# A change to a kernel

A Trainium2 kernel in Tile. Each change is traced through the code before it is run; then its result is given, and at the end why.

## The inputs

From the reference program:

~~~python
D_MODEL = 1024
BATCH = 1
SEQ = 2048
DEPTH = 1
DEC_BATCH = 1
DEC_SEQ = 32
PAST_LEN = 512
CHUNK = 64
WINDOW = 128
WIN_CHUNKS = WINDOW // CHUNK
BAND = (WIN_CHUNKS + 1) * CHUNK
HEAD_DIM = 64
ATTN_WIDTH = D_MODEL // 2
N_Q_HEADS = ATTN_WIDTH // HEAD_DIM
N_KV_HEADS = 2
GROUP = N_Q_HEADS // N_KV_HEADS
GLA_WIDTH = D_MODEL - ATTN_WIDTH
GLA_HEADS = 4
GLA_DV = GLA_WIDTH // GLA_HEADS
GLA_DK = GLA_DV // 2
GLA_LOWRANK = 16
GLA_TAU = 16.0
D_FF = 4 * D_MODEL
EPS = 1e-6
IN_SIZES = (N_Q_HEADS * HEAD_DIM,
            N_KV_HEADS * HEAD_DIM,
            N_KV_HEADS * HEAD_DIM,
            GLA_HEADS * GLA_DK,
            GLA_HEADS * GLA_DK,
            GLA_HEADS * GLA_DV,
            GLA_WIDTH,
            GLA_LOWRANK)
N_IN = sum(IN_SIZES)
IN_SPLITS = [sum(IN_SIZES[:i + 1]) for i in range(len(IN_SIZES) - 1)]
kernel_name = "hybrid_swa_sink_gla_stream_step"
_drawn_inputs = setup_inputs
def setup_inputs(seed: int = 0) -> dict:
    key = jax.random.key(seed)
    ks = jax.random.split(key, 20)
    f32 = jnp.float32
    nrm = lambda k, shape, s=1.0: jax.random.normal(k, shape, f32) * s
    return {
        "x_prompt": nrm(ks[0], (BATCH, SEQ, D_MODEL)),
        "x_sample": nrm(ks[1], (DEC_BATCH, DEC_SEQ, D_MODEL)),
        "cache_k": nrm(ks[2], (DEPTH, DEC_BATCH, WINDOW, N_KV_HEADS, HEAD_DIM)),
        "cache_v": nrm(ks[3], (DEPTH, DEC_BATCH, WINDOW, N_KV_HEADS, HEAD_DIM)),
        "state_gla": nrm(ks[4], (DEPTH, DEC_BATCH, GLA_HEADS, GLA_DK, GLA_DV)),
        "g_mix": 1.0 + nrm(ks[5], (DEPTH, D_MODEL), 0.02),
        "w_in": nrm(ks[6], (DEPTH, D_MODEL, N_IN), D_MODEL ** -0.5),
        "w_alpha": nrm(ks[7], (DEPTH, GLA_LOWRANK, GLA_HEADS * GLA_DK), GLA_LOWRANK ** -0.5),
        "b_alpha": nrm(ks[8], (DEPTH, GLA_HEADS * GLA_DK), 0.1),
        "g_q": 1.0 + nrm(ks[9], (DEPTH, HEAD_DIM), 0.02),
        "g_k": 1.0 + nrm(ks[10], (DEPTH, HEAD_DIM), 0.02),
        "sinks": nrm(ks[11], (DEPTH, N_Q_HEADS), 0.5),
        "g_gla_out": 1.0 + nrm(ks[12], (DEPTH, GLA_DV), 0.02),
        "w_out": nrm(ks[13], (DEPTH, D_MODEL, D_MODEL), D_MODEL ** -0.5),
        "g_ffn": 1.0 + nrm(ks[14], (DEPTH, D_MODEL), 0.02),
        "w_up": nrm(ks[15], (DEPTH, D_MODEL, D_FF), D_MODEL ** -0.5),
        "w_down": nrm(ks[16], (DEPTH, D_FF, D_MODEL), D_FF ** -0.5),
    }
def setup_inputs(seed=0):
    import zlib
    import numpy as np
    out = dict(_drawn_inputs(seed))
    spreads = {}
    factors = {'g_q': 199.083, 'sinks': 200.0, 'g_gla_out': 60.176, 'g_ffn': 9.937}
    for name, (base, spread) in spreads.items():
        noise = np.random.default_rng([zlib.crc32(name.encode()), seed]).standard_normal(out[name].shape)
        drawn = base * np.exp(spread * noise) if base else spread * noise
        out[name] = __import__('jax').numpy.asarray(drawn.astype(out[name].dtype))
    for name, factor in factors.items():
        out[name] = (out[name] * factor).astype(out[name].dtype)
    return out
~~~

## The kernel

This version passes the check below. Parts that the changes do not touch are left out, as marked.

~~~python
from contextlib import ExitStack
import numpy as np
import concourse.bass as bass
import concourse.tile as tile
from concourse import mybir
from concourse._compat import with_exitstack
F32 = mybir.dt.float32
F32R = mybir.dt.float32r
I32 = mybir.dt.int32
AF = mybir.ActivationFunctionType
ALU = mybir.AluOpType
AX = mybir.AxisListType
PSUM = bass.MemoryType.PSUM
DRAM = bass.MemoryType.DRAM
NOSYNC = mybir.DependencyInfo(mybir.DependencyClass.NoSync, mybir.DependencyReason.DATA)
P = 128
# ... lines 17 to 19 left out
NS = 32
EPS = 1e-6
LEVELS = (64, 32, 16, 8, 4, 2, 1)
class Builder:
    def __init__(self, ctx, tc, a, o, nt=NT, ffn=True):
# ... lines 25 to 27 left out
        self.V, self.S, self.G, self.T, self.Q = nc.vector, nc.scalar, nc.gpsimd, nc.tensor, nc.sync
# ... lines 29 to 36 left out
        tiles = list(range(nt)) + [nt]
# ... lines 38 to 48 left out
    def rows(self, t):
        return NS if t == self.nt else P
# ... lines 51 to 64 left out
        return self.psm.tile([P, 512], F32, tag="mm", name=name)
    def ps_s(self, name):
        return self.pss.tile([P, 512], F32, tag="s2", name=name)
# ... lines 68 to 72 left out
    def mm(self, out, lhsT, rhs, start, stop):
        n = 1
        for d in rhs.shape[1:]:
            n *= d
        m = 1
        for d in lhsT.shape[1:]:
            m *= d
        if rhs.dtype == F32R:
            ns = max(n / 2.4 + 2.5, 0.835 * m)
        else:
            ns = 4 * n / 2.4 + 5
            if m <= 64:
                ns /= 2
        self._pe(self.T.matmul(out, lhsT, rhs, start=start, stop=stop), ns)
    def tr(self, out, in_):
        r = in_.shape[0]
        self._pe(self.T.transpose(out=out, in_=in_, identity=self.ident[:r, :r]), 109)
    def table(self, *args, **kw):
        ins = self.S.activation(*args, **kw)
        if self.last_table is not None:
            self.tc.add_manual_dep(ins.ins, self.last_table.ins.name, NOSYNC, reason="table order")
        self.last_table = ins
    def spawn(self, gen, delay=0):
        task = [self.clock + delay, self.seq, gen]
        self.seq += 1
        self.tasks.append(task)
        return task
# ... lines 100 to 129 left out
        V = self.V
# ... lines 131 to 134 left out
        V.tensor_scalar(out=yi, in0=ms.bitcast(I32), scalar1=1, scalar2=None, op0=ALU.logical_shift_right)
        V.tensor_scalar(out=yi, in0=yi, scalar1=-1, scalar2=0x5F3759DF, op0=ALU.mult, op1=ALU.add)
        for _ in range(3):
# ... lines 138 to 141 left out
    def rms(self, xt, sq, r, name):
        ss = self.small.tile([P, 1], F32, tag="ss", name=f"ss_{name}")[:r]
        self.S.activation(sq[:r], xt[:r], AF.Square, accum_out=ss)
        self.V.tensor_scalar(out=ss, in0=ss, scalar1=1.0 / D, scalar2=EPS, op0=ALU.mult, op1=ALU.add)
        return self.rsqrt(ss, r, 1, name)
    def split_weight(self, src, hi, lo, hi_eng="act", lo_eng="pool", parts=1):
        k, c = src.shape[1], src.shape[2]
        tile_ = self.io_tile("stage")[:, : k * c].rearrange("p (k c) -> p k c", k=k)
# ... lines 150 to 159 left out
    def cols_pair(self, w, c0, name, engs=(("act", "pool"), ("act", "pool")), k0=0, nk=KB):
# ... lines 161 to 166 left out
    def wide_pairs(self, w, c0, name, engs=(("act", "pool"), ("act", "pool")), parts=range(2)):
        return [self.cols_pair(w, c0, f"{name}{j}", engs, 4 * j, 4) for j in parts]
    def rows_pair(self, w, k0, name, engs=(("act", "pool"), ("act", "pool"))):
# ... lines 170 to 174 left out
    def attention_phase(self):
        tc, a, V, S, G, Q = self.tc, self.a, self.V, self.S, self.G, self.Q
        nt = self.nt
        w_in = a["w_in"].rearrange("(k p) n -> p k n", p=P)
        with ExitStack() as ctx:
            wx = ctx.enter_context(tc.tile_pool(name="wx1a", bufs=1))
            wk = ctx.enter_context(tc.tile_pool(name="wk1a", bufs=2))
# ... lines 182 to 192 left out
            def front(t, xT=None):
# ... lines 194 to 201 left out
                h, l, off = nT[t]
# ... lines 203 to 217 left out
            def store(t):
                r = self.rows(t)
                h, l, off = nT[t]
# ... lines 221 to 253 left out
            def token_gemm(ps, t, w):
                h, l, off = nT[t]
                ts = slice(off, off + self.rows(t))
                self.gemm_wide(ps, lambda kb: h[:, kb, ts], lambda kb: l[:, kb, ts], w)
            def project_q(t):
                r = self.rows(t)
                rs = self.rstd[:r, t : t + 1]
                qk = wk.tile([P, 5, 2, 64], F32, tag="qk", name=f"qk_{t}", bufs=3)
                sq = self.io_tile(f"sq_{t}")[:, :640].rearrange("p (j v d) -> p j v d", j=5, v=2)
# ... lines 263 to 268 left out
            def project_kv(t, qk, sq):
                r = self.rows(t)
                rs = self.rstd[:r, t : t + 1]
                ps = self.ps_m(f"zkv_{t}")[:r, :272]
                token_gemm(ps, t, [[x[:, 4 * j : 4 * j + 4, :] for x in wkv] for j in range(2)])
                pk = ps[:, 0:P].rearrange("p (v d) -> p v d", v=2)
# ... lines 275 to 280 left out
                ss = self.small.tile([P, 10], F32, tag="ssqk", name=f"ssqk_{t}")[:r]
# ... lines 282 to 311 left out
            def transposed_qk(t, qk, kn, ca):
# ... lines 313 to 316 left out
                pk = self.ps_s(f"kTp_{t}")
# ... lines 318 to 323 left out
            def attend_sample(qk, kn, v, ca):
                ck = wk.tile([P, P], F32, tag="ck", name="ck", bufs=1)
                cv = wk.tile([P, P], F32, tag="cv", name="cv", bufs=1)
# ... lines 327 to 330 left out
                pt, pk = transposed_qk(nt, qk, kn, ca)
# ... lines 332 to 336 left out
                pk = self.ps_s("ckT")[:, :P]
# ... lines 338 to 344 left out
                for kvh in range(2):
                    hp = slice(kvh * 64, kvh * 64 + 64)
# ... lines 347 to 357 left out
                pa = self.ps_s("pa_s").rearrange("p (v m) -> p v m", v=4)
# ... lines 359 to 368 left out
                for kvh in range(2):
                    cs, us = slice(kvh * 64, kvh * 64 + 64), slice(kvh * P, kvh * P + P)
# ... lines 371 to 375 left out
            def attend(t, qk, kn, v, ca):
                yield 8500
                pt, pk = transposed_qk(t, qk, kn, ca)
# ... lines 379 to 384 left out
                for ch in range(2):
                    for kvh in range(2):
                        hp, cs = slice(kvh * 64, kvh * 64 + 64), slice(kvh * 64, kvh * 64 + 64)
# ... lines 388 to 398 left out
                for ch in range(2):
                    if t == 0:
                        parts.append([(vb[:, 0], 0, 64)] if ch == 0 else [(v, 0, P)])
                        k0 = P
                    elif ch == 0:
                        parts.append([(st[t - 1][1], 0, P), (vb[:, 0], P, 64)])
                        k0 = 0
                    else:
                        parts.append([(v, 64, P), (st[t - 1][2][:, 1], 0, 64)])
                        k0 = 64
                    n = sum(p[2] for p in parts[ch])
                    Pt = wk.tile([P, 4, 192], F32, tag="P", name=f"P_{t}_{ch}", bufs=4)
                    Pc.append(Pt)
                    sps = [self.ps_s(f"S_{t}_{ch}_{kvh}").rearrange("p (j k) -> p j k", j=2)[:, :, :n] for kvh in range(2)]
                    for jp in range(2):
                        for kvh in range(2):
                            hp = slice(kvh * 64, kvh * 64 + 64)
                            self.mm(
                                sps[kvh][:, jp], qT[hp, ch, 2 * jp : 2 * jp + 2, :].rearrange("p j t -> p (j t)"),
                                kW[hp, k0 : k0 + n], True, True,
                            )
                    for kvh in range(2):
                        sp = sps[kvh]
                        us = slice(2 * kvh, 2 * kvh + 2)
                        V.reduce_max(mx[:, ch, us], sp, axis=AX.X)
                        V.scalar_tensor_tensor(
                            out=negm[:, ch, us], in0=mx[:, ch, us], scalar=-0.125, in1=nsnk[:, us], op0=ALU.mult, op1=ALU.min
                        )
                        for jp in range(2):
                            u = 2 * kvh + jp
                            S.activation(
                                Pt[:, u, :n], sp[:, jp], AF.Exp, bias=negm[:, ch, u : u + 1], scale=0.125,
                                accum_out=rsum[:, ch, u : u + 1],
                            )
                    rd = softmax_tail(rsum[:, ch], negm[:, ch], snk, 4, f"{t}_{ch}")
                    Pb = wk.tile([P, 2, 2, 64], F32, tag="Pb", name=f"Pb_{t}_{ch}", bufs=4)
                    Pbs.append(Pb)
                    for _, a0, m in parts[ch]:
                        src, rb = Pt[:, :, a0 : a0 + m], rd.unsqueeze(2).broadcast_to([P, 4, m])
                        dst = src if m == P else Pb.rearrange("p jp v k -> p v jp k")
                        if m == 64:
                            src, rb = (x.rearrange("p (v jp) k -> p v jp k", v=2) for x in (src, rb))
                        (G if ch == 0 else V).tensor_tensor(out=dst, in0=src, in1=rb, op=ALU.mult)
                    yield 3000
                yield 2000
                o = self.ps_s(f"O_{t}").rearrange("p (j t) -> p j t", j=4)
                for ch in range(2):
                    ops = []
                    for vt, a0, m in parts[ch]:
                        pp = self.ps_s(f"pT_{t}_{ch}_{m}")
                        if m == P:
                            for u in range(4):
                                self.tr(pp[:, u * P : (u + 1) * P], Pc[ch][:, u, a0 : a0 + m])
                            pT = wk.tile([P, 512], F32, tag="pA", name=f"pS_{t}_{ch}_{m}")
                        else:
                            for jp in range(2):
                                self.tr(pp[:, jp * P : (jp + 1) * P], Pbs[ch][:, jp].rearrange("p v k -> p (v k)"))
                            pT = wk.tile([P, 256], F32, tag="pB", name=f"pS_{t}_{ch}_{m}")
                        S.activation(pT, pp[:, : 4 * m], AF.Copy)
                        ops.append((vt, m, pT))
                    yield 3500
                    tc_ = slice(ch * 64, ch * 64 + 64)
                    last = len(ops) - 1
                    for i, (vt, m, pT) in enumerate(ops):
                        if m == 64:
                            self.mm(o[:, :, tc_], vt, pT, i == 0, i == last)
                            continue
                        for kvh in range(2):
                            cs = slice(kvh * 64, kvh * 64 + 64)
                            self.mm(o[cs, :, tc_], vt[:, cs], pT[:, kvh * 256 : (kvh + 1) * 256], i == 0, i == last)
                aT = self.mid.tile([P, 4, P], F32, tag="mo", name=f"aT_{t}", bufs=2)
                S.activation(aT, o, AF.Copy)
                Q.dma_start(self.mixT[t][:, 0:4, :], aT)
            VB = [c.tile([P, 2, P], F32, tag=f"VB{i}", name=f"VB{i}") for i in range(4)]
            for x in VB:
                G.memset(x, 0.0)
            z = {}
            for i, t in enumerate(order):
# ... lines 477 to 491 left out
                self.spawn(attend_sample(*z.pop(t)) if t == nt else attend(t, *z.pop(t)))
# ... lines 493 to 501 left out
            self.dec0 = self.spawn(self.decay(0))
            self.gla_toks = {0: self.gla_tokens(0, self.halves[0])}
            (nh, nl), N, _ = self.gla_toks[0]
            self.head0 = [
                self.gla_cols(w, p, f"z{x}_0_{p}", lambda kb: nh[:, kb, :N], lambda kb: nl[:, kb, :N], N)
                for w, p, x in ((self.wqg, 0, "q"), (self.wqg, 1, "q"), (self.wkg, 0, "k"))
# ... lines 508 to 510 left out
    def load_gla_consts(self):
        a, c, Q, V = self.a, self.mid, self.Q, self.V
        ct = lambda shape, name, dt=F32: c.tile(shape, dt, tag=name, name=name, bufs=1)
        masks, d0 = ct([P, 7, 32], "masks", I32), ct([P, 288], "d0")
        wal, bal = ct([16, 256], "wal"), self.bal
        one, ones = ct([P, 1], "one"), ct([P, 2], "ones")
        with self.tc.issue_after(self.weights_in):
            Q.dma_start(wal, a["w_alpha"])
            Q.dma_start(d0, a["resets"])
            Q.dma_start(masks, a["masks"])
        V.memset(one, 1.0)
        V.memset(ones, 0.0)
        V.memset(ones[:64, 0:1], 1.0)
        V.memset(ones[64:, 1:2], 1.0)
        self.gla_consts = masks, d0, wal, bal, one, ones
    def prepare_gla(self, part):
        w_in = self.a["w_in"].rearrange("(k p) n -> p k n", p=P)
        if part == 0:
            self.wqg = self.cols_pair(w_in, 768, "wqg", self.GLA_ENG)
            self.wkg = self.cols_pair(w_in, 1024, "wkg", self.GLA_ENG)
            self.wvg = self.wide_pairs(w_in, 1280, "wvg", self.GLA_ENG, (0,))
        else:
            self.wvg += self.wide_pairs(w_in, 1280, "wvg", self.GLA_ENG, (1,))
    def gla_tokens(self, h, tiles):
        pair = self.tok_pair(f"nTb_{h}", 288)
        rb = self.mid.tile([P, 288], F32, tag="rb", name=f"rb_{h}")
        off = 0
        for t in tiles:
            r = self.rows(t)
            for x, src in zip(pair, self.nTd[t]):
                self.Q.dma_start(x[:, :, off : off + r].bitcast(F32), src)
            self.Q.dma_start(rb[:, off : off + r], self.rsd[t].rearrange("r o -> o r").broadcast_to([P, r]))
            off += r
        return pair, off, rb
    def gla_cols(self, wt, p, name, rh, rl, N):
        ps = self.ps_m(name)[:, :N]
        cols = slice(p * P, (p + 1) * P)
        self.gemm(ps, lambda kb: wt[0][:, kb, cols], lambda kb: wt[1][:, kb, cols], rh, rl)
        return ps
    def decay(self, h, tail=None):
        V, S, Q = self.V, self.S, self.Q
        _, d0, wal, bal, one, _ = self.gla_consts
        tiles = self.halves[h]
        N = sum(self.rows(t) for t in tiles)
        resets = d0 if h == 0 else d0[:, NS:]
        tmp = self.io_tile(f"la_{h}")
        la, ca = tmp[:, :576].rearrange("p (q t) -> p q t", q=2), tmp[:16, 576:864]
        off = 0
        for t in tiles:
            Q.dma_start(ca[:, off : off + self.rows(t)], self.cad[t])
            off += self.rows(t)
        yield 5000 + 4000 * (h == 0)
        cc = self.cc[h] = self.mid.tile([P, 2, 288], F32, tag="cc", name=f"cc_{h}")
        for p in range(2):
            ps = self.ps_s(f"la_{h}_{p}")[:, :N]
            self.mm(ps, wal[:, p * P : (p + 1) * P], ca[:, :N], True, True)
            S.activation(la[:, p, :N], ps, AF.Abs, bias=bal[:, p : p + 1])
            V.tensor_scalar(out=cc[:, p, :N], in0=ps, scalar1=bal[:, p : p + 1], scalar2=0.0, op0=ALU.add, op1=ALU.min)
        self.table(la[:, :, :N], la[:, :, :N], AF.Exp, scale=-1.0)
        self.table(la[:, :, :N], la[:, :, :N], AF.Ln, bias=one)
        if tail:
            tail(h)
        V.tensor_tensor(out=la[:, :, :N], in0=cc[:, :, :N], in1=la[:, :, :N], op=ALU.subtract)
        for p in range(2):
            V.tensor_tensor_scan(
                out=cc[:, p, :N], data0=resets, data1=la[:, p, :N], initial=0.0, op0=ALU.mult, op1=ALU.add
            )
    def gla_phase(self):
        tc, a, V, S, G, Q = self.tc, self.a, self.V, self.S, self.G, self.Q
        nt = self.nt
        with ExitStack() as ctx:
            wk = ctx.enter_context(tc.tile_pool(name="wk1b", bufs=2))
            c = ctx.enter_context(tc.tile_pool(name="c1b", bufs=1))
            masks, d0, wal, bal, one, ones = self.gla_consts
            ggla = c.tile([P, P], F32, tag="ggla", name="ggla")
# ... lines 586 to 601 stand in the diff
                    self._resume(glas[n])
            def gates(h):
                for t in halves[h]:
                    r = self.rows(t)
                    reach(len(gs) - 5, 4)
                    g = gs[t] = wk.tile([P, 512], F32, tag="g", name=f"g_{t}", bufs=5)
                    Q.dma_start(g[:r], self.rgd[t])
                    self.table(g[:r], g[:r], AF.Silu)
                    gv = g[:r].rearrange("p (h v) -> p h v", h=4)
                    G.tensor_tensor(out=gv, in0=gv, in1=ggla[:r].unsqueeze(1).broadcast_to([r, 4, P]), op=ALU.mult)
            def project(h):
# ... lines 613 to 640 stand in the diff
                    self.gemm_wide(ps, lambda kb: nh[:, kb, ts], lambda kb: nl[:, kb, ts], wvg)
                    reach(len(vs) - 3, 3)
                    vs[t] = self.io_tile(f"v_{t}")
                    S.activation(vs[t][:r, :512], ps, AF.Copy, scale=self.rstd[:r, t : t + 1])
                    vready.add(t)
                    if h == len(halves) - 1 and i == len(tiles) - 1:
                        self.prepare_ffn(2)
                    if i == 2:
# ... lines 649 to 655 stand in the diff
            def after(n, s):
                for _ in range(60):
                    if n < 0 or stage[n] >= s:
# ... lines 659 to 676 stand in the diff
                self.table(ec[:, :, :L], cv, AF.Exp, scale=1.0 / 16)
                if not first:
                    Qc = wk.tile([P, 2, P], F32, tag="Qc", name=f"Qc_{t}", bufs=3)
# ... lines 680 to 717 stand in the diff
                AT = wk.tile([P, 4, P], F32, tag="AT", name=f"AT_{t}")
                ps = self.ps_s(f"dg_{t}")
                for p in range(2):
                    for t0 in range(0, L, 64):
                        r = slice(t0, min(t0 + 64, L))
                        self.mm(ps[r, 2 * p : 2 * p + 2], qk[:, p, r], ones, True, True)
                dg = self.small.tile([P, 4], F32, tag="dg", name=f"dg_{t}")
                V.tensor_copy(dg[:L], ps[:L, :4])
                for hd in range(4):
                    S.activation(AT[:L, hd, :L], self.ident[:L, :L], AF.Copy, scale=dg[:L, hd : hd + 1])
                stage[n] = 1
                yield 4000
                def K(li):
                    return Es[0][:, li] if li < 4 else Es[1][:, li - 4]
# ... lines 732 to 738 stand in the diff
                for gi, (l0, l1) in enumerate(((0, 3), (3, 7)) if L == P else ((0, NL),)):
# ... lines 740 to 761 stand in the diff
                            dst = AT[r, :, r].rearrange("s a (n h m) -> s a n h m", h=2, m=m)[:, :, :, 1, :]
                            src = at[li][r].rearrange("s p h (n m) -> s (p h) n m", m=m)
                            mk = masks[r, LEVELS.index(m), :w].rearrange("s (n m) -> s n m", m=m)
                            V.copy_predicated(dst, mk.unsqueeze(1).broadcast_to([L // nh, 4, w // m, m]), src)
                    if l1 < NL:
                        yield 800
                stage[n] = 2
                yield 10000 if t != nt - 1 else 5000
                yield from after(n - 1, 3)
                yield from after(n - 2, 4)
                while t not in vready:
                    yield 500
                v, sq, g = vs[t][:, :512], vs[t][:, 512:], gs[t]
                while self.clock < self.state_clock + 2500:
# ... lines 776 to 813 stand in the diff
                pg = self.ps_s(f"gTp_{t}").rearrange("p (h t) -> p h t", h=4)[:, :, :L]
                for hd in range(4):
                    self.tr(pg[:, hd], g[:L, hd * P : (hd + 1) * P])
                gT = self.mid.tile([P, 4, P], F32, tag="mo", name=f"gT_{t}", bufs=2)
                S.activation(gT[:, :, :L], pg, AF.Copy)
                Q.dma_start(self.mixT[t][:, 4:8, :], gT[:, :, :L])
                stage[n] = 4
            gates(0)
            for h in range(len(halves)):
                if h + 1 < len(halves):
                    self.gla_toks[h + 1] = self.gla_tokens(h + 1, halves[h + 1])
                project(h)
            self.prepare_ffn(3)
            self.finish()
# ... lines 828 to 834 stand in the diff
    def load_mix(self, g, hi, lo):
        off = 0
        for t, t0, t1 in g:
            r = t1 - t0
            m = self.io_tile(f"m_{t}_{t0}")[:, : KB * r].rearrange("p (k t) -> p k t", k=KB)
            self.Q.dma_start(m, self.mixT[t][:, :, t0:t1])
            ts = slice(off, off + r)
            n = KB // len(hi)
            for j, (h, l) in enumerate(zip(hi, lo)):
                ks = slice(j * n, (j + 1) * n)
                self.S.activation(h[:, :, ts], m[:, ks], AF.Copy)
                self.V.tensor_tensor(out=l[:, :, ts], in0=m[:, ks], in1=h[:, :, ts].bitcast(F32), op=ALU.subtract)
            off += r
    def project_out(self, f, N, rhs, wo, name):
        ps = (self.ps_s if f % 2 else self.ps_m)(f"op{name}_{f}")[:, :N]
        cs = slice(f % 4 * P, (f % 4 + 1) * P)
        w = lambda kb, x: wo[f // 4][kb // 4][x][:, kb % 4, cs]
        self.gemm(ps, lambda kb: w(kb, 0), lambda kb: w(kb, 1), lambda kb: rhs(kb, 0), lambda kb: rhs(kb, 1))
        return ps
    def prepare_ffn(self, part):
        if not self.with_ffn:
            return
        if part == 0:
            self.wo = self.load_wout(0, (0,))
            return
        N = self.size(self.pieces[0][0])
        if part < 3:
            h, l = self.tok_pair(f"m{part - 1}", N)
            self.load_mix(self.pieces[0][part - 1], [h], [l])
            self.mix.append(lambda kb, x: (h, l)[x][:, kb, :])
            return
        self.wo += self.load_wout(0, (1,), (("act", "pool"), ("dve", "dve")))
        self.op0 = []
        for f in range(KB):
            ps = self.project_out(f, N, self.mix[0], self.wo, "0_0")
            if f % 3 == 0:
                tmp = self.io_tile(f"op0_{f}")
            self.op0.append(tmp[:, f % 3 * N : (f % 3 + 1) * N])
            self.S.activation(self.op0[-1], ps, AF.Copy)
    @staticmethod
    def size(g):
        return sum(t1 - t0 for _, t0, t1 in g)
    def ffn_phase(self, pieces):
        tc, a, V, S, G, Q = self.tc, self.a, self.V, self.S, self.G, self.Q
        nt = self.nt
        NM = max(self.size(g) for p in pieces for g in p)
        H = KB // 2
        with ExitStack() as ctx:
            late = ctx.enter_context(tc.tile_pool(name="late2", bufs=1))
            wk = ctx.enter_context(tc.tile_pool(name="wk2", bufs=1))
            w_up = a["w_up"].rearrange("(k p) n -> p k n", p=P)
            w_dn = a["w_down"].rearrange("(k p) n -> p k n", p=P)
            NF = a["w_up"].shape[1] // 256
            wo = self.wo
            mem = lambda pool, n, name, dt=F32R: pool.tile([P, n], dt, tag=name, name=name)
            tok = {x: [mem(late, H * NM, x + y) for y in "hl"] for x in ("T3", "B22")}
            umem = [[mem(late, NM, f"u{x}{i}") for i in range(4)] for x in "hl"]
            cmem = [mem(late, NM, f"cb{i}", F32) for i in range(2)]
            rmem = [mem(late, NM, "r0", F32), mem(late, NM + 160, "r1", F32)]
            ymem = [mem(wk, KB * NM, f"y{gi}", F32) for gi in range(2)]
            tok |= {x: [mem(wk, H * NM, x + y) for y in "hl"] for x in ("T4", "T1", "T2", "B11", "B21")}
            rmem.append(mem(wk, NM, "r2", F32))
            view = lambda x, n: x[:, : H * n].rearrange("p (k t) -> p k t", k=H)
            f32 = lambda x: x.bitcast(F32)
            def load_y(pi, gi):
                N = self.size(pieces[pi][gi])
                yt = ymem[gi][:, : KB * N].rearrange("p (k t) -> p k t", k=KB)
                off = 0
                for t, t0, t1 in pieces[pi][gi]:
                    src = (a["xT_sample"] if t == nt else a["xT_prompt"][t])[:, :, t0:t1]
                    self.y_loads = Q.dma_start(yt[:, :, off : off + t1 - t0], src).ins
                    off += t1 - t0
                return yt
            def next_mix(pi, gi):
                n = self.size(pieces[pi][gi])
                names = (("T2", "T4"), ("T3", "B22"))[gi]
                hi, lo = ([view(tok[x][y], n) for x in names] for y in range(2))
                self.load_mix(pieces[pi][gi], hi, lo)
                mix[gi] = lambda kb, x: (hi, lo)[x][kb // H][:, kb % H, :]
            def token_sums(name, N, accs):
                n = next(n for n in range(1, N) if N % n == 0 and N // n <= P)
                r = N // n
                ps = self.ps_s(f"ss_{name}")[:r, : 2 * n]
                for c in range(2 * n):
                    acc = accs[c // n][:, c % n * r : (c % n + 1) * r]
                    self.mm(ps[:, c : c + 1], acc, self.ones, True, True)
                ms = self.small.tile([P, 8], F32, tag="msy", name=f"msy_{name}", bufs=1)[:r, : 2 * n]
                V.tensor_scalar(out=ms, in0=ps, scalar1=1.0 / D, scalar2=EPS, op0=ALU.mult, op1=ALU.add)
                return self.rsqrt(ms, r, 2 * n, f"y{name}")
            def token_scale(name, N, rs, gi):
                r, n = rs.shape[0], rs.shape[1] // 2
                rb = self.ps_s(f"rb_{name}_{gi}")[:, :N]
                for c in range(n):
                    x = rs[:, gi * n + c : gi * n + c + 1].broadcast_to([r, P])
                    self.mm(rb[:, c * r : (c + 1) * r], x, self.ident[:r, :r], True, True)
                S.activation(cb[gi], rb, AF.Copy)
            def up_weights(b, name):
                raw = []
                for k in range(2):
                    x = self.io_tile("stage")[:, : H * 256].rearrange("p (k c) -> p k c", k=H)
                    self.last_load = Q.dma_start(x, w_up[:, H * k : H * k + H, 256 * b : 256 * b + 256]).ins
                    raw.append(x)
                A = lambda m, k: raw[k - 1][:, :, (m - 1) * P : m * P]
                ts = [self.w_tile(f"{name}_{i}").rearrange("p (i x k c) -> p i x k c", i=2, x=2, k=H) for i in range(4)]
                names = ("A11", "A12", "S1", "S2", "S4", "S3", "A22")
                ws = dict(zip(names, ((t[:, i, 0], t[:, i, 1]) for t in ts for i in range(2))))
                def pair(x, src):
                    h, l = ws[x]
                    S.activation(h, src, AF.Copy)
                    G.tensor_tensor(out=l, in0=src, in1=f32(h), op=ALU.subtract)
                tt = lambda o, x, y, op: G.tensor_tensor(out=o, in0=x, in1=y, op=op)
                pair("A11", A(1, 1))
                pair("A12", A(1, 2))
                pair("A22", A(2, 2))
                tt(A(2, 2), A(2, 1), A(2, 2), ALU.add)
                tt(A(2, 1), A(1, 1), A(2, 1), ALU.subtract)
                tt(A(1, 1), A(2, 2), A(1, 1), ALU.subtract)
                pair("S1", A(2, 2))
                tt(A(1, 2), A(1, 2), A(1, 1), ALU.subtract)
                pair("S2", A(1, 1))
                pair("S3", A(2, 1))
                pair("S4", A(1, 2))
                return ws
            engs = (("act", "pool"), ("act", "pool"))
            weights = lambda pi, b: (up_weights(b, f"wu{pi}_{b}"), self.rows_pair(w_dn, 2 * b, f"wd{pi}_{b}", engs))
            mix = list(self.mix)
            y = [load_y(0, gi) for gi in range(2)]
            for pi, groups in enumerate(pieces):
                N = self.size(groups[0])
                T = {x: [view(m, N) for m in tok[x]] for x in tok}
                uh, ul = ([m[:, :N] for m in u] for u in umem)
                cb, r = ([m[:, :N] for m in x] for x in (cmem, rmem))
                g = lambda f: self.gffn[:, f : f + 1]
                ws = {}
                def pair(x, k, src, scale=1.0):
                    h, l = (m[:, k, :] for m in T[x])
                    S.activation(h, src, AF.Copy, scale=scale)
                    if isinstance(scale, float):
                        V.tensor_tensor(out=l, in0=src, in1=f32(h), op=ALU.subtract)
                    else:
                        V.scalar_tensor_tensor(out=l, in0=src, scalar=scale, in1=f32(h), op0=ALU.mult, op1=ALU.subtract)
                def residual(gi, f, ps):
                    yf = y[gi][:, f, :]
                    V.tensor_tensor(out=ps, in0=ps, in1=yf, op=ALU.add)
                    S.activation(yf, ps, AF.Copy)
                    return yf
                def square(gi, f, sq):
                    acc, yf = sums[gi], y[gi][:, f, :]
                    S.activation(sq if f else acc, yf, AF.Square)
                    if f:
                        V.tensor_tensor(out=acc, in0=acc, in1=sq, op=ALU.add)
                def diff(k, out, in0, tmp):
                    S.activation(tmp, y[1][:, k, :], AF.Copy, scale=g(k))
                    V.scalar_tensor_tensor(out=out, in0=in0, scalar=g(H + k), in1=tmp, op0=ALU.mult, op1=ALU.subtract)
                def fused(x, scale, ps, op):
                    V.scalar_tensor_tensor(out=ps, in0=x, scalar=scale, in1=ps, op0=ALU.mult, op1=op)
# ... lines 991 to 994 left out
                def second_group(f, ps):
# ... lines 996 to 998 left out
                    if f < H:
                        V.tensor_tensor(out=ps, in0=ps, in1=y[0][:, f, :], op=ALU.subtract)
                        pair("T1", f, ps, g(f))
                    else:
                        k = f - H
                        diff(k, ps, ps, r[2] if f % 2 else tmp)
                        fused(y[0][:, k, :], g(k), ps, ALU.add)
                        pair("T2", k, ps)
                        fused(y[0][:, f, :], g(f), ps, ALU.subtract)
# ... lines 1008 to 1034 left out
                r0, r1, r2 = r
# ... lines 1036 to 1047 left out
                def up_first(p2):
                    p5 = product(0, "S1", "T1")
                    tt(r2, product(0, "S2", "T2"), r0)
                    rs = token_sums(pi, N, sums)
# ... lines 1052 to 1070 left out
                def down(b, gi, first=0):
# ... lines 1072 to 1074 left out
                    for f, mi in order + [(f, mi) for f in range(first, KB) for mi in range(2)]:
# ... lines 1076 to 1085 left out
                        if b == NF - 1:
                            off = 0
                            for t, t0, t1 in joined[gi]:
                                dst = self.o["yT_sample"][fs] if t == nt else self.o["yT_prompt"][fs, t0:t1]
# ... lines 1090 to 1092 left out
                for grp in groups:
                    at = [(t * P + t0, t * P + t1) for t, t0, t1 in grp if t != nt]
# ... lines 1095 to 1120 left out
    def build(self):
# ... lines 1122 to 1130 left out
        self.pieces, at = [], 0
        for n in (320, 360, 360):
            piece = []
            for gi in range(2):
# ... lines 1135 to 1137 left out
                at = end
            self.pieces.append(piece)
        self.cc, self.mix = {}, []
        with self.tc.tile_pool(name="tok1", bufs=4) as self.tok, self.tc.tile_pool(name="mid1", bufs=2) as self.mid:
# ... lines 1142 to 1148 left out
def _arrays(inputs):
    A = {k: np.asarray(v) for k, v in inputs.items()}
# ... lines 1151 to 1171 left out
    out["packed"] = np.concatenate(
        [
            np.eye(P, dtype=np.float32),
            np.tile(A["g_q"].reshape(64), 2)[:, None],
# ... lines 1176 to 1181 left out
        axis=1,
# ... lines 1183 to 1223 left out
    for name, shape in _OUTS.items():
# ... lines 1225 to 1229 left out
~~~

## The check

Each version is built for the chip and then run in the instruction-level simulator with its race detector on. The run must end, and the outputs must be finite and agree with the reference within bounds. A version can fail by a data race, a semaphore race, a deadlock, NaN or inf, wrong values, a read of memory that it has not written, or a refusal by the build. The simulator fills memory that was never written with NaN and refuses most reads of bytes that still belong to an earlier tile. Tile gives a tile its slot at its first write; tiles of one tag take their slots in the order in which the code first writes them, while other ready work may be reordered; a deadlock over slots is found when the kernel is built.

## Change 1, to the kernel above

~~~diff
--- before.py
+++ after.py
@@ -586,16 +586,13 @@
             Q.dma_start(ggla, a["g_gla"])
             St = {}
             for key in ("p", "s"):
-                St[key] = c.tile([P, 2, 2, P], F32, tag=f"S{key}", name=f"S{key}")
-                G.memset(St[key], 0.0)
-            Qb = [c.tile([P, 7, 2, 2, 64], F32, tag=f"Qb{i}", name=f"Qb{i}") for i in range(2)]
-            for x in Qb:
-                G.memset(x, 0.0)
+                St[key] = c.tile([P, 2, P], F32, tag=f"S{key}", name=f"S{key}")
+            G.memset(St["p"], 0.0)
             for p in range(2):
                 for hh in range(2):
-                    Q.dma_start(St["s"][hh * 64 : hh * 64 + 64, p, hh, :], a["state_gla"][2 * p + hh])
+                    Q.dma_start(St["s"][hh * 64 : hh * 64 + 64, p, :], a["state_gla"][2 * p + hh])
             halves = self.halves
-            vs, gs, vready, cnt, glas, stage, decs = {}, {}, set(), [0], [], {}, {0: self.dec0}
+            vs, gs, vready, glas, stage, decs = {}, {}, set(), [], {}, {0: self.dec0}
             def reach(n, s):
                 while n >= 0 and stage[n] < s:
                     self.clock = max(self.clock, glas[n][0])
@@ -613,28 +610,31 @@
                 tiles = halves[h]
                 (nh, nl), N, rb = self.gla_toks.pop(h)
                 rh, rl = (lambda kb: nh[:, kb, :N]), (lambda kb: nl[:, kb, :N])
-                qg = wk.tile([P, 2, 288], F32, tag="qg", name=f"qg_{h}")
-                kg = wk.tile([P, 2, 288], F32, tag="kg", name=f"kg_{h}")
-                for wt, dst, sc, nm in ((self.wqg, qg, 0.125, "q"), (self.wkg, kg, 1.0, "k")):
+                kq = wk.tile([P, 4 * 288], F32, tag="kq", name=f"kq_{h}")
+                offs = np.cumsum([0] + [self.rows(t) for t in tiles])
+                runs = [(0, 1, NS)] * (len(tiles) == 3) + [(N - 2 * P, 2, P)]
+                for wt, x, sc, nm in ((self.wqg, 1, 0.125, "q"), (self.wkg, 0, 1.0, "k")):
                     for p in range(2):
                         if h == 0 and self.head0:
                             ps = self.head0.pop(0)
                         else:
                             ps = self.gla_cols(wt, p, f"z{nm}_{h}_{p}", rh, rl, N)
-                        V.scalar_tensor_tensor(out=dst[:, p, :N], in0=ps, scalar=sc, in1=rb[:, :N], op0=ALU.mult, op1=ALU.mult)
+                        for at, j, L in runs:
+                            dst = kq[:, 4 * at : 4 * (at + j * L)].rearrange("q (j x p t) -> q x p j t", j=j, x=2, p=2)[:, x, p]
+                            src, rbs = (y[:, at : at + j * L].rearrange("q (j t) -> q j t", j=j) for y in (ps, rb))
+                            V.scalar_tensor_tensor(out=dst, in0=src, scalar=sc, in1=rbs, op0=ALU.mult, op1=ALU.mult)
                 wvg = self.wvg
                 if h == len(halves) - 1:
                     self.prepare_ffn(1)
                     self.prepare_ffn(0)
                 self.finish(decs[h])
-                offs = np.cumsum([0] + [self.rows(t) for t in tiles])
                 for i, t in enumerate(tiles):
                     r = self.rows(t)
                     if i < 2:
                         n = len(glas)
                         reach(n - 2, 2)
                         glas.append(None)
-                        glas[n] = self.spawn(gla_tile(n, t, int(offs[i]), qg, kg, self.cc[h]), 0 if i else 0)
+                        glas[n] = self.spawn(gla_tile(n, t, int(offs[i]), kq, self.cc[h]), 0 if i else 0)
                         self.tick()
                     ts = slice(int(offs[i]), int(offs[i]) + r)
                     ps = self.ps_m(f"zv_{t}")[:r]
@@ -649,7 +649,7 @@
                         n = len(glas)
                         reach(n - 2, 2)
                         glas.append(None)
-                        glas[n] = self.spawn(gla_tile(n, t, int(offs[i]), qg, kg, self.cc[h]), 0)
+                        glas[n] = self.spawn(gla_tile(n, t, int(offs[i]), kq, self.cc[h]), 0)
                         self.tick()
                     if i == len(tiles) - 2 and h + 1 < len(halves):
                         decs[h + 1] = self.spawn(self.decay(h + 1, gates), 1500)
@@ -659,18 +659,20 @@
                         return
                     yield 500
                 reach(n, s)
-            def gla_tile(n, t, off, qg, kg, cc):
+            def halves_of(kq, L, m):
+                a = kq[:, 0, 0]
+                return bass.AP(a.tensor, a.offset, [a.ap[0], [2 * m, L // m], [2 * L + m, 2], [1, m]])
+            def gla_tile(n, t, off, kq, cc):
                 stage[n] = 0
                 L = self.rows(t)
                 key = "s" if t == nt else "p"
                 St_ = St[key]
                 tk = slice(off, off + L)
-                q, k, cv = qg[:, :, tk], kg[:, :, tk], cc[:, :, tk]
+                kq, cv = kq[:, 4 * off : 4 * (off + L)].rearrange("q (x p t) -> q x p t", x=2, p=2), cc[:, :, tk]
+                k, q = kq[:, 0], kq[:, 1]
                 lv = [m for m in LEVELS if m < L]
                 NL = len(lv)
                 first = key == "p" and t == 0
-                Qt = Qb[cnt[0] % 2]
-                cnt[0] += 1
                 qk = wk.tile([P, 2, P], F32, tag="qkp", name=f"qkp_{t}")
                 (G if 0 else V).tensor_tensor(out=qk[:, :, :L], in0=q, in1=k, op=ALU.mult)
                 ec = wk.tile([P, 2, P], F32, tag="ec", name=f"ec_{t}", bufs=3)
@@ -680,38 +682,30 @@
                     (G if 0 else V).tensor_tensor(out=Qc[:, :, :L], in0=q, in1=ec[:, :, :L], op=ALU.mult)
                 Es = []
                 for gi, g_ in enumerate([list(range(0, 4)), list(range(4, NL + 1))]):
-                    E = wk.tile([P, 4, 2, P], F32, tag="E", name=f"E_{t}_{gi}", bufs=4)
+                    E = wk.tile([P, 4, 2 * P], F32, tag="E", name=f"E_{t}_{gi}", bufs=4)
+                    E = E[:, :, : 2 * L].rearrange("q s (p t) -> q s p t", p=2)
                     for s_, li in enumerate(g_):
-                        ev = E[:, s_, :, :L]
+                        ev = E[:, s_]
                         if li == NL:
                             G.tensor_tensor(
                                 out=ev, in0=cv[:, :, L - 1 : L].broadcast_to([P, 2, L]), in1=cv, op=ALU.subtract
                             )
                             continue
                         m = lv[li]
-                        nb = L // (2 * m)
-                        c5 = cv.rearrange("q p (n h m) -> q p n h m", h=2, m=m)
-                        e5 = ev.rearrange("q p (n h m) -> q p n h m", h=2, m=m)
-                        ref = c5[:, :, :, 0, m - 1 : m].broadcast_to([P, 2, nb, m])
-                        G.tensor_tensor(out=e5[:, :, :, 0, :], in0=ref, in1=c5[:, :, :, 0, :], op=ALU.subtract)
-                        G.tensor_tensor(out=e5[:, :, :, 1, :], in0=c5[:, :, :, 1, :], in1=ref, op=ALU.subtract)
+                        c4, e4 = (x.rearrange("q p (n u) -> q p n u", u=2 * m) for x in (cv, ev))
+                        ref = c4[:, :, :, m - 1 : m].broadcast_to([P, 2, L // (2 * m), 2 * m])
+                        G.tensor_tensor(out=e4, in0=c4, in1=ref, op=ALU.subtract)
                     ng = len(g_)
-                    self.table(E[:, :ng, :, :L], E[:, :ng, :, :L], AF.Exp, scale=1.0 / 16)
+                    S.activation(E[:, :ng], E[:, :ng], AF.Abs)
+                    self.table(E[:, :ng], E[:, :ng], AF.Exp, scale=-1.0 / 16)
                     for s_, li in enumerate(g_):
+                        ev = E[:, s_]
                         if li == NL:
+                            V.tensor_tensor(out=ev, in0=ev, in1=k, op=ALU.mult)
                             continue
                         m = lv[li]
-                        for hh in range(2):
-                            hp = slice(hh * 64, hh * 64 + 64)
-                            (G if li % 4 < 0 else V).tensor_tensor(
-                                out=Qt[hp, li, :, hh, : L // 2].rearrange("q p (n m) -> q p n m", m=m),
-                                in0=q[hp].rearrange("q p (n h m) -> q p n h m", h=2, m=m)[:, :, :, 1, :],
-                                in1=E[hp, s_, :, :L].rearrange("q p (n h m) -> q p n h m", h=2, m=m)[:, :, :, 1, :],
-                                op=ALU.mult,
-                            )
-                    V.tensor_tensor(
-                        out=E[:, :ng, :, :L], in0=E[:, :ng, :, :L], in1=k.unsqueeze(1).broadcast_to([P, ng, 2, L]), op=ALU.mult
-                    )
+                        e4 = ev.rearrange("q p (n h m) -> q (p n) h m", h=2, m=m)
+                        V.tensor_tensor(out=e4, in0=e4, in1=halves_of(kq, L, m), op=ALU.mult)
                     Es.append(E)
                 yield 9000
                 yield from after(n - 2, 3)
@@ -732,7 +726,7 @@
                 pk = self.ps_s(f"kdp_{t}")
                 kd = K(NL)
                 for p in range(2):
-                    self.tr(pk[:L, p * P : (p + 1) * P], kd[:, p, :L])
+                    self.tr(pk[:L, p * P : (p + 1) * P], kd[:, p])
                 kdT = wk.tile([P, 256], F32, tag="kdT", name=f"kdT_{t}")
                 S.activation(kdT[:L], pk[:L, :256], AF.Copy)
                 nh = max(1, L // 64)
@@ -740,22 +734,33 @@
                     ps = self.ps_s(f"A{gi}_{t}")
                     at, c0 = {}, 0
                     for li in range(l0, l1):
-                        w = 64 if lv[li] == 64 else L // nh // 2
+                        m = lv[li]
+                        w = 64 if m == 64 else L // nh // 2
                         at[li] = ps[:, c0 : c0 + 4 * w].rearrange("s (p h x) -> s p h x", p=2, h=2)
                         c0 += 4 * w
                         for p in range(2):
-                            if w == 64:
-                                self.mm(at[li][p * 64 : p * 64 + 64, p], K(li)[:, p, :64], Qt[:, li, p], True, True)
+                            if m == 64:
+                                for hh in range(2):
+                                    hp = slice(hh * 64, hh * 64 + 64)
+                                    x = K(li)[hp, p]
+                                    self.mm(at[li][p * 64 : p * 64 + 64, p, hh], x[:, :64], x[:, 64:], True, True)
                                 continue
                             for a0 in range(nh):
                                 r = slice(a0 * 64, a0 * 64 + L // nh)
-                                self.mm(at[li][r, p], K(li)[:, p, r], Qt[:, li, p, :, a0 * w : (a0 + 1) * w], True, True)
+                                for hh in range(2):
+                                    x = K(li)[hh * 64 : hh * 64 + 64, p, r]
+                                    q2 = x.rearrange("q (n h m) -> q n h m", h=2, m=m)[:, :, 1, :]
+                                    self.mm(at[li][r, p, hh], x, q2, True, True)
                     for li in range(l0, l1):
                         m = lv[li]
                         w = at[li].shape[3]
                         if m == 64:
                             for p in range(2):
                                 S.activation(AT[:64, 2 * p : 2 * p + 2, 64:], at[li][p * 64 : p * 64 + 64, p], AF.Copy)
+                            continue
+                        if m == 32:
+                            for r0 in (0, 64):
+                                S.activation(AT[r0 : r0 + 32, :, r0 + 32 : r0 + 64], at[li][r0 : r0 + 32].rearrange("s p h x -> s (p h) x"), AF.Copy)
                             continue
                         for a0 in range(nh):
                             r = slice(a0 * 64, a0 * 64 + L // nh)
@@ -776,38 +781,35 @@
                     yield self.state_clock + 2500 - self.clock
                 o = self.ps_s(f"go_{t}")
                 for p in range(2):
-                    if not first:
-                        self.mm(
-                            o[:L, p * 256 : p * 256 + 256], Qc[:, p, :L], St_[:, p].rearrange("k h v -> k (h v)"), True, False
-                        )
+                    for hh in range(2):
+                        hd, hp = 2 * p + hh, slice(hh * 64, hh * 64 + 64)
+                        if not first:
+                            self.mm(o[:L, hd * P : (hd + 1) * P], Qc[hp, p, :L], St_[hp, p], True, False)
                     for hh in range(2):
                         hd = 2 * p + hh
                         cs = slice(hd * P, (hd + 1) * P)
                         self.mm(o[:L, cs], AT[:L, hd, :L], v[:L, cs], first, first or hh == 1)
-                ds = self.ps_s(f"dS_{t}").rearrange("k (p h v) -> k p h v", p=2, h=2)
+                ds = self.ps_s(f"dS_{t}")[:, :256].rearrange("k (p v) -> k p v", p=2)
                 for p in range(2):
                     for hh in range(2):
                         k0, v0 = p * P + hh * 64, (2 * p + hh) * P
-                        self.mm(ds[hh * 64 : hh * 64 + 64, p, hh], kdT[:L, k0 : k0 + 64], v[:L, v0 : v0 + P], True, True)
+                        self.mm(ds[hh * 64 : hh * 64 + 64, p], kdT[:L, k0 : k0 + 64], v[:L, v0 : v0 + P], True, True)
                 if key == "p":
                     self.state_clock = self.clock
                 for p in range(2):
-                    for hh in range(2):
-                        hp = slice(hh * 64, hh * 64 + 64)
-                        V.scalar_tensor_tensor(
-                            out=St_[hp, p, hh, :], in0=St_[hp, p, hh, :], scalar=ec[hp, p, L - 1 : L], in1=ds[hp, p, hh, :],
-                            op0=ALU.mult, op1=ALU.add,
-                        )
-                S.activation(v[:L], o[:L], AF.Copy)
-                S.activation(sq[:L], o[:L], AF.Square)
+                    V.scalar_tensor_tensor(
+                        out=St_[:, p], in0=St_[:, p], scalar=ec[:, p, L - 1 : L], in1=ds[:, p], op0=ALU.mult, op1=ALU.add
+                    )
                 ss = self.small.tile([P, 4], F32, tag="ssg", name=f"ssg_{t}")[:L]
-                V.reduce_sum(ss, sq[:L].rearrange("p (h v) -> p h v", h=4), axis=AX.X)
+                for hd in range(4):
+                    cs = slice(hd * P, (hd + 1) * P)
+                    S.activation(sq[:L, cs], o[:L, cs], AF.Square, accum_out=ss[:, hd : hd + 1])
                 V.tensor_scalar(out=ss, in0=ss, scalar1=1.0 / P, scalar2=EPS, op0=ALU.mult, op1=ALU.add)
                 rs = self.rsqrt(ss, L, 4, f"g{t}")
                 for hd in range(4):
                     cs = slice(hd * P, (hd + 1) * P)
                     V.scalar_tensor_tensor(
-                        out=g[:L, cs], in0=v[:L, cs], scalar=rs[:, hd : hd + 1], in1=g[:L, cs], op0=ALU.mult, op1=ALU.mult
+                        out=g[:L, cs], in0=o[:L, cs], scalar=rs[:, hd : hd + 1], in1=g[:L, cs], op0=ALU.mult, op1=ALU.mult
                     )
                 stage[n] = 3
                 yield 10000 if t in (nt - 2, nt - 1) else 21000
@@ -828,7 +830,7 @@
             for key, name in (("p", "s_prompt"), ("s", "s_sample")):
                 for p in range(2):
                     for hh in range(2):
-                        Q.dma_start(self.o[name][2 * p + hh], St[key][hh * 64 : hh * 64 + 64, p, hh, :])
+                        Q.dma_start(self.o[name][2 * p + hh], St[key][hh * 64 : hh * 64 + 64, p, :])
     def load_wout(self, pi, halves=range(2), engs=(("act", "pool"), ("act", "pool"))):
         w_out = self.a["w_out"].rearrange("(k p) n -> p k n", p=P)
         return [self.wide_pairs(w_out, 512 * fh, f"wo{pi}_{fh}", engs) for fh in halves]
~~~

### Trace

1. Hunks in order.
- State: `St` shrinks from [P,2,2,P] to [P,2,P]; `Qb` and the memset of `St["s"]` go; the DMA fills `St["s"][hh*64:hh*64+64, p, :]`.
- `project`: `qg`, `kg` become one tile `kq` [P,1152], written per entry of `runs`; `offs` moves up.
- The two `spawn` calls pass `kq`.
- `halves_of`: a hand-built AP over `kq`; `k`, `q` are views of `kq`; `Qt`, `cnt` go.
- `E` becomes [P,4,256] viewed to 2L; one subtract per level, Abs, Exp with scale -1/16, in-place multiply by `halves_of`.
- `kd[:, p]` in the transpose.
- Level matmuls into `A{gi}_{t}` (tag s2) split per `hh` with 64-partition operands; a new `m == 32` ScalarE copy.
- `go_{t}`: state matmul split per `hh`; `dS_{t}` narrowed to 256 columns; the Square and the final multiply read `o` in PSUM.
- The state store index.

2. State coverage. Four DMAs, p in 0,1 and hh in 0,1, cover partitions 0-127 for both p of `St["s"]`, so the dropped memset leaves no gap. `St["p"]` is zeroed whole. The update at t=0 reads zero times `ec` plus `ds`. The store uses the same index as the load.

3. `kq` layout. Do the writer and the reader agree? With three tiles N=288, `runs` = [(0,1,32),(32,2,128)]; with two tiles N=256, [(0,2,128)]. Run (0,1,32) writes columns 0:128 as (x p t); run (32,2,128) writes 128:1152, tile j at 128+512j. `gla_tile` reads `4*off : 4*(off+L)`: off=0, L=32 gives 0:128; off=32 gives 128:640; off=160 gives 640:1152. x=0 is k and x=1 is q on both sides (`(self.wqg, 1, ...)`, `k, q = kq[:, 0], kq[:, 1]`). This needs the sample tile first in its half; the line building `halves` is left out, though `resets = d0 if h == 0 else d0[:, NS:]` fits that order. SBUF bytes: 4608 per slot against 2×2304 before, and `Qb` is gone, so space falls.

4. `halves_of`. Element (g, h, i) sits at g·2m + h·(2L+m) + i, g < L/m. Inside the tile block k is at p·L+t and q at 2L+p·L+t. For `e4` = "q (p n) h m", g = p·L/(2m)+n, so g·2m = p·L+2mn. h=0 gives k at token 2mn+i; h=1 gives q at token 2mn+m+i. L=128, m=64: the largest offset is 128+320+63 = 511, the last column of the block. L=32, m=1: 62+65 = 127, also inside. All later steps stay within the row.

5. `E` values. Old first half: exp((ref−c)/16); old second half: exp((c−ref)/16). `cc` is a scan of min(x,0) − ln(1+exp(−|x|)), never positive, so c falls along a tile and both exponents are −|c−ref|/16. For `li == NL`, c_last − c ≤ 0 gives the same. The magnitudes are at most 1, so no overflow arises. For L=32, lv = 16,8,4,2,1, NL=5, groups [0..3] and [4,5]; `E[:, :ng]` covers only written slots. The Trainium skill, "ScalarE: Activation LUTs", lists abs among the functions in every table set, so the Abs between table calls needs no switch.

6. Level values. For m<64, lhsT `x` now holds k·E in first halves and q·E in second halves. Output rows s in a second half become q·q products instead of k·q, finite either way. The old rows there were also unwanted, so the `masks` of `copy_predicated` had to reject them; the mask contents are left out. For m=32 the new copy takes rows r0:r0+32 (first halves) into columns r0+32:r0+64, the right block. Columns: gi=0 uses 256+128+128 = 512; gi=1 uses 4×128 = 512; the sample uses 5×64 = 320. All fit one bank.

7. Row tiles in the level matmuls. Before, lhsT was `K(li)[:, p, :64]` on all 128 partitions against a zero-padded `Qt`. Now, m=64, p=0:
- hh=0: `x = K(0)[0:64, 0]`, out `at[0][0:64, 0, 0]` = partitions 0-63, columns 0:64.
- hh=1: `x = K(0)[64:128, 0]`, out partitions 0-63, columns 64:128.
The tile row follows the operands' start partition, 0 and then 64, as the Trainium skill, "TensorE: Matmul & The Clock Gate", states; it also says matmuls in distinct row groups run concurrently, starting a few ns apart. Both outputs lie in the one tile `ps = self.ps_s(f"A{gi}_{t}")`, [P,512] fp32, one 2 KiB bank, quadrants 0 and 1. Does anything separate them? The columns are disjoint, both are TensorE instructions, and Tile gives two TensorE instructions on a bank queue order only. `self.mm` ends in `self._pe`, whose body is left out; no printed line puts a wait between the two. The Trainium skill, "PSUM — Partial Sum Buffer", says different row tiles may not access one bank at the same time, that software must synchronise them, and that such writes of one tiling mode into one bank × quadrant raise the collision error at four or more fp32 columns. Here each writes 64. This is a PSUM bank conflict between adjacent instructions.

8. The same pair recurs. m=32, p=0, a0=0: rows 0-63 into partitions 0-63, columns 256:288, then rows 64-127 into partitions 0-63, columns 288:320. Sample, m=16: partitions 0-31, columns 0:16 and 16:32, again rows 0-63 then 64-127. Whichever tile runs first meets it. The attention code, by contrast, gives each `kvh` row tile its own `sps[kvh]` tile, which is the separation missing here.

9. `go_{t}`, `not first`, p=0. hh=0: `Qc[0:64]`, columns 0:128, start=True. hh=1: `Qc[64:128]`, columns 128:256, start=True. This is a second row-tile pair in one bank. It also has a flag fault: the second start clears the written-bits of the whole bank on the written quadrants, so the matmul `self.mm(o[:L, cs], AT[:L, hd, :L], v[:L, cs], first, ...)` with hd=0 and start False overwrites columns 0:128 instead of adding. Heads 0 and 2 lose the q·S term; heads 1 and 3 keep it. That yields finite wrong values for the sample and every t>0, or a refusal over two open groups; it comes after step 7 in each tile.

10. `ds`: both hh use K rows 0:L and write partitions 0-63 and 64-127, different quadrants; all of [128, 2, 128] is written before the update reads it, with one PSUM tensor input. Reads of `o` by ScalarE and VectorE are ordered through `ss` and `rs`; each `accum_out` column is read only after its write.

11. Weighing. Layouts, values and space close. Two faults stand: the unsynchronised row-tile writes into one bank (steps 7-9), present on every schedule since the matmuls are adjacent, and the lost accumulation in `go`, which shows only later or at the final comparison. The race detector should report the conflict in the first `A0` tile. If it does not model row tiles, the fault of step 9 follows. The forecast is a PSUM bank conflict.

Verdict before the run: it fails with a data race (chance of passing: 3 in 100).

### Result

The version failed with a data race.

~~~text
PsumBankConflict: PSUM bank conflict (core 0): PE WRITE(A0_16_4689) and the earlier PE WRITE(A0_16_4689) both use PSUM bank 4, partitions 0-31, and nothing orders them: the earlier instruction is PE instruction #1910 and engine PE is only synchronized with PE instructions through #1842. PSUM collision: two Tensor Engine matmuls from different row tiles (stationary operands at SBUF partitions 0 and 64, tiling mode 64x32) write the same PSUM bank quadrant (partitions 0-31 and 0-31) without ordering. The PE array runs different row tiles of one tiling mode concurrently; on trn2 this is NRT error 1004 (PSUM_COLLISION) at 4 or more fp32 columns per matmul and silently wrong sums at 1-2 columns.
Prior Instruction I-4690 :  PE Matmult out=[dt.float32@A0_16_4689_set:[[512, 32], [1, 16]]] in=[dt.float32@E_16_0_4557_set+16:[[1024, 64], [1, 16]], dt.float32@E_16_0_4557_set:[[1024, 64], [1, 32]]] start_tensor_calc=True stop_tensor_calc=True tile_size=(64, 32) tile_position=(0, 0) 
Current Instruction I-4691 :  PE Matmult out=[dt.float32@A0_16_4689_set+16:[[512, 32], [1, 16]]] in=[dt.float32@E_16_0_4557_set+65552:[[1024, 64], [1, 16]], dt.float32@E_16_0_4557_set+65536:[[1024, 64], [1, 32]]] start_tensor_calc=True stop_tensor_calc=True tile_size=(64, 32) tile_position=(64, 0) 
~~~

## Trying a fix

Trace steps 7 to 9 already found this fault. For tile 16 (the sample), I-4690 and I-4691 are step 8's m=16 pair: rows 0 and 64, columns 0:16 and 16:32, one bank quadrant of `A0_16`. Step 9's `go` pair repeats it and also loses its accumulation.

~~~diff
--- before.py
+++ after.py
@@ -679,6 +679,9 @@
                 self.table(ec[:, :, :L], cv, AF.Exp, scale=1.0 / 16)
                 if not first:
-                    Qc = wk.tile([P, 2, P], F32, tag="Qc", name=f"Qc_{t}", bufs=3)
-                    (G if 0 else V).tensor_tensor(out=Qc[:, :, :L], in0=q, in1=ec[:, :, :L], op=ALU.mult)
+                    Qc = wk.tile([P, 2, 2, P], F32, tag="Qc", name=f"Qc_{t}", bufs=3)
+                    G.memset(Qc, 0.0)
+                    for hh in range(2):
+                        hp = slice(hh * 64, hh * 64 + 64)
+                        V.tensor_tensor(out=Qc[hp, :, hh, :L], in0=q[hp], in1=ec[hp, :, :L], op=ALU.mult)
                 Es = []
                 for gi, g_ in enumerate([list(range(0, 4)), list(range(4, NL + 1))]):
@@ -732,11 +735,11 @@
                 nh = max(1, L // 64)
                 for gi, (l0, l1) in enumerate(((0, 3), (3, 7)) if L == P else ((0, NL),)):
-                    ps = self.ps_s(f"A{gi}_{t}")
+                    ps = [self.ps_s(f"A{gi}_{t}_{hh}") for hh in range(2)]
                     at, c0 = {}, 0
                     for li in range(l0, l1):
                         m = lv[li]
                         w = 64 if m == 64 else L // nh // 2
-                        at[li] = ps[:, c0 : c0 + 4 * w].rearrange("s (p h x) -> s p h x", p=2, h=2)
-                        c0 += 4 * w
+                        at[li] = [x[:, c0 : c0 + 2 * w].rearrange("s (p x) -> s p x", p=2) for x in ps]
+                        c0 += 2 * w
                         for p in range(2):
                             if m == 64:
@@ -744,5 +747,5 @@
                                     hp = slice(hh * 64, hh * 64 + 64)
                                     x = K(li)[hp, p]
-                                    self.mm(at[li][p * 64 : p * 64 + 64, p, hh], x[:, :64], x[:, 64:], True, True)
+                                    self.mm(at[li][hh][p * 64 : p * 64 + 64, p], x[:, :64], x[:, 64:], True, True)
                                 continue
                             for a0 in range(nh):
@@ -751,22 +754,26 @@
                                     x = K(li)[hh * 64 : hh * 64 + 64, p, r]
                                     q2 = x.rearrange("q (n h m) -> q n h m", h=2, m=m)[:, :, 1, :]
-                                    self.mm(at[li][r, p, hh], x, q2, True, True)
+                                    self.mm(at[li][hh][r, p], x, q2, True, True)
                     for li in range(l0, l1):
                         m = lv[li]
-                        w = at[li].shape[3]
+                        w = at[li][0].shape[2]
                         if m == 64:
                             for p in range(2):
-                                S.activation(AT[:64, 2 * p : 2 * p + 2, 64:], at[li][p * 64 : p * 64 + 64, p], AF.Copy)
+                                for hh in range(2):
+                                    S.activation(AT[:64, 2 * p + hh, 64:], at[li][hh][p * 64 : p * 64 + 64, p], AF.Copy)
                             continue
                         if m == 32:
                             for r0 in (0, 64):
-                                S.activation(AT[r0 : r0 + 32, :, r0 + 32 : r0 + 64], at[li][r0 : r0 + 32].rearrange("s p h x -> s (p h) x"), AF.Copy)
+                                for hh in range(2):
+                                    dst = AT[r0 : r0 + 32, :, r0 + 32 : r0 + 64].rearrange("s (p h) x -> s p h x", h=2)[:, :, hh]
+                                    S.activation(dst, at[li][hh][r0 : r0 + 32], AF.Copy)
                             continue
                         for a0 in range(nh):
                             r = slice(a0 * 64, a0 * 64 + L // nh)
-                            dst = AT[r, :, r].rearrange("s a (n h m) -> s a n h m", h=2, m=m)[:, :, :, 1, :]
-                            src = at[li][r].rearrange("s p h (n m) -> s (p h) n m", m=m)
                             mk = masks[r, LEVELS.index(m), :w].rearrange("s (n m) -> s n m", m=m)
-                            V.copy_predicated(dst, mk.unsqueeze(1).broadcast_to([L // nh, 4, w // m, m]), src)
+                            for hh in range(2):
+                                dst = AT[r, :, r].rearrange("s (p b) (n h m) -> s p b n h m", b=2, h=2, m=m)[:, :, hh, :, 1, :]
+                                src = at[li][hh][r].rearrange("s p (n m) -> s p n m", m=m)
+                                V.copy_predicated(dst, mk.unsqueeze(1).broadcast_to([L // nh, 2, w // m, m]), src)
                     if l1 < NL:
                         yield 800
@@ -783,11 +790,9 @@
                 for p in range(2):
                     for hh in range(2):
-                        hd, hp = 2 * p + hh, slice(hh * 64, hh * 64 + 64)
-                        if not first:
-                            self.mm(o[:L, hd * P : (hd + 1) * P], Qc[hp, p, :L], St_[hp, p], True, False)
-                    for hh in range(2):
                         hd = 2 * p + hh
                         cs = slice(hd * P, (hd + 1) * P)
-                        self.mm(o[:L, cs], AT[:L, hd, :L], v[:L, cs], first, first or hh == 1)
+                        if not first:
+                            self.mm(o[:L, cs], Qc[:, p, hh, :L], St_[:, p], True, False)
+                        self.mm(o[:L, cs], AT[:L, hd, :L], v[:L, cs], first, True)
                 ds = self.ps_s(f"dS_{t}")[:, :256].rearrange("k (p v) -> k p v", p=2)
                 for p in range(2):
~~~

Each level bank now receives one row tile, 256 columns at most. In `go`, zero-padded `Qc` spans 128 rows, so the row-tile pair disappears; each head closes its group before the next start, so both terms add. `Qc` grows by 3 KiB over three slots, less than the removed `Qb` held. Two live `A` tiles copy the attention's `sps` pattern, making a slot deadlock unlikely. Left-out mask contents and view handling remain the risk. Chance of passing: 82 in 100.

The patched version passed the check.

The pass confirms the cause for the level banks, where each head's row tile now has its own tile. The `go` repair cures its fault too, but was not tested alone, and the patched version was not run on a chip. It gives up the unpadded 64-partition state operand: `Qc` doubles, with a memset per tile. The level copies double in number.

## Why change 1 failed

The deciding rule is in the Trainium skill, "PSUM — Partial Sum Buffer": different row tiles of one tiling mode may not write one bank × quadrant together, and software must order them. Queue order does not. Before the change, 128-partition operands against the zero-padded `Qt` and `St_` kept the level and state matmuls of both heads out of separate row tiles. A chip would be harmed: at this width the message and the skill page both give error 1004.

The trace in hindsight. Steps 7 and 8 decided it, with the right rule and the reported pair. The message settles the doubt over the left-out `_pe` for that pair (no ordering wait) and shows that the race detector models row tiles. Step 3 rested on the left-out `halves` order, and step 6 on left-out mask contents; the patched version keeps that layout and masking, which supports both. Step 9's lost q·S term for heads 0 and 2 was never reached by a run; the patched version does not have it.

To carry over. When a change splits a 128-partition matmul into operands starting at partitions 0 and 64, check that no two row tiles write one bank × quadrant with nothing that orders them. A PSUM tile for each row tile is the simple way; disjoint columns of one bank quadrant do not separate them. Check too that two `start=True` matmuls do not open groups in the same bank and quadrant before the first group's accumulation.
